# A change to a kernel

A Trainium2 kernel in raw Bass. Each change is traced through the code before it is run; then its result is given, and at the end why.

## The inputs

From the reference program:

~~~python
D_MODEL = 1024
BATCH = 1
SEQ = 256
DEPTH = 1
GDN_HEADS = 4
GDN_HEAD_DIM = 128
GDN_WIDTH = GDN_HEADS * GDN_HEAD_DIM
CONV_WIDTH = 4
CHUNK = 64
SWA_HEADS = 8
SWA_HEAD_DIM = 64
SWA_WIDTH = SWA_HEADS * SWA_HEAD_DIM
DILATED_CONFIGS = ((128, 1), (512, 4), (2048, 16))
BAND_BLOCK = 128
MIX_WIDTH = GDN_WIDTH + SWA_WIDTH
IN_SIZES = (3 * GDN_WIDTH, GDN_WIDTH, GDN_HEADS, GDN_HEADS, SWA_WIDTH, SWA_WIDTH, SWA_WIDTH)
IN_COLS = sum(IN_SIZES)
IN_SPLITS = tuple(int(c) for c in np.cumsum(IN_SIZES)[:-1])
D_FF = 2816
FFN_CONV_WIDTH = 3
RMS_EPS = 1e-6
L2_EPS = 1e-6
DEPTH_2 = 2
N_MIXERS = 2
N_LAYERS_A = (DEPTH_2 + 1) // 2
N_LAYERS_B = DEPTH_2 // 2
A_HEADS = 8
A_HEAD_DIM = 64
A_V_DIM = 2 * A_HEAD_DIM
Q_BLOCK = 128
T5_BUCKETS = 32
T5_MAX_DIST = 1024
B_HEADS = 16
B_HEAD_DIM = D_MODEL // B_HEADS
LEFT_CHUNKS = 8
BAND = (LEFT_CHUNKS + 1) * CHUNK
MAX_REL = 256
N_EXPERTS = 16
N_GROUPS = 4
E_PER_GROUP = N_EXPERTS // N_GROUPS
TOPK_GROUPS = 1
TOP_K = 2
def setup_inputs(seed=0):
    out = dict(first_inputs(seed))
    for name, value in second_inputs(seed + 1).items():
        if name != "x":
            out[name + "_2"] = value
    return out
def setup_inputs(seed=0):
    import zlib
    import numpy as np
    out = dict(_drawn_inputs(seed))
    spreads = {}
    factors = {'norm_mix_g_2': 5.085,
     'a_q_gain_2': 3.217,
     'a_k_gain_2': 3.998,
     'a_subln_g_2': 3.554,
     'b_q_gain_2': 8.0,
     'b_k_gain_2': 8.0,
     'b_rel_bias_2': 4.99}
    for name, (base, spread) in spreads.items():
        noise = np.random.default_rng([zlib.crc32(name.encode()), seed]).standard_normal(out[name].shape)
        drawn = base * np.exp(spread * noise) if base else spread * noise
        out[name] = __import__('jax').numpy.asarray(drawn.astype(out[name].dtype))
    for name, factor in factors.items():
        out[name] = (out[name] * factor).astype(out[name].dtype)
    return out
~~~

## The kernel

This version passes the check below. Parts that the changes do not touch are left out, as marked.

~~~python
from contextlib import ExitStack
import numpy as np
import concourse.bass as bass
from concourse import mybir
P = 128
S = 256
T = S // P
D = 1024
KC = D // P
HALF = 512
RING = 6
AHEAD = 4
# ... lines 13 to 20 left out
GDN_W = 512
# ... lines 22 to 25 left out
N_EXP = 16
F_EXP = 512
GROUPS = 4
PER_GROUP = N_EXP // GROUPS
PASS_UNITS = 12 * PER_GROUP
PASSES = GROUPS + 1
MOE_UNITS = PASS_UNITS * PASSES
# ... lines 33 to 40 left out
C_DIST = C_LEV + 128 * len(LEVELS)
C_CNT = C_DIST + 384
# ... lines 43 to 49 stand in the diff
V_MIX = 24
V_FFN = 40
# ... lines 52 to 72 left out
U_WO = [U_QKV[0] + 24, 0]
U_MOE = [U_WO[0] + 8, 0]
U_QKV[1] = U_MOE[0] + MOE_UNITS
U_WO[1] = U_QKV[1] + 24
U_MOE[1] = U_WO[1] + 8
# ... lines 78 to 89 left out
def constants():
    c = np.zeros((P, C_END), np.float32)
# ... lines 92 to 103 left out
    c[:, C_DIST:C_DIST + 384] = np.where(cnt > 0, dist, 1e30)
    for n in range(511):
# ... lines 106 to 111 stand in the diff
    with ctx:
        def sb(name, shape, dt=F32):
            return ctx.enter_context(nc.sbuf_tensor(name, shape, dt))
        def sem(name):
            return ctx.enter_context(nc.semaphore(name))
        wraw = sb("wraw", [P, RING, UNITW])
        whi = sb("whi", [P, RING, UNITW], F32R)
        wlo = sb("wlo", [P, RING, UNITW], F32R)
        a_hi = sb("a_hi", [P, KC, S], F32R)
        a_lo = sb("a_lo", [P, KC, S], F32R)
        he_hi = sb("he_hi", [P, 2, S], F32R)
        he_lo = sb("he_lo", [P, 2, S], F32R)
# ... lines 124 to 131 stand in the diff
        vec = sb("vec", [P, V_END])
        row = sb("row", [P, R_END])
        mrow = sb("mrow", [P, 2, D])
        mcol = sb("mcol", [P, 32])
        silc = sb("silc", [P, KC])
        sm = sb("sm", [P, 640])
        work = sb("work", [P, 17444])
        psum = [ctx.enter_context(nc.psum_tensor(f"bank{n}", [P, 512], F32)) for n in range(8)]
# ... lines 140 to 147 left out
        def wk(at, *shape):
            return view(work, at, shape)
        mflat = mrow[:, :, :].rearrange("p a b -> p (a b)")
        def mk(at, *shape):
            return view(mflat, at, shape)
        full = wk(0, KC, S)
# ... lines 154 to 174 left out
        slot_full = wk(0, KC, P)
# ... lines 176 to 189 left out
        q_t = wk(6144, KC, S)
        k_t = wk(8192, KC, S)
        toe = wk(10240, B_H, S)
# ... lines 193 to 198 stand in the diff
        M_SS, M_MS, M_RS = 0, 2, 4
        M_EPS = 6
        M_LAMN = 7
        M_CC = 8
        M_LG = 16
# ... lines 204 to 212 left out
        M_RC = 556
# ... lines 214 to 224 left out
        small_hi, small_lo = sem("small_hi"), sem("small_lo")
# ... lines 226 to 234 left out
        ba_ps, ba_evac = sem("ba_ps"), sem("ba_evac")
# ... lines 236 to 250 left out
        t5_ps, t5_copied, t5_out, toe_in, toe_done = (sem("t5_ps"), sem("t5_copied"), sem("t5_out"),
# ... lines 252 to 256 left out
        rt_ps, rt_sig, mask_done, rank_ps, table_done = (sem("rt_ps"), sem("rt_sig"), sem("mask_done"),
# ... lines 258 to 263 left out
            sem("o_lo_done"), sem("sel_s_done"), sem("selt_ps"), sem("selt_done"))
# ... lines 265 to 270 stand in the diff
        ada_dve_ld = [sem(f"ada_dve_ld{n}") for n in range(3)]
# ... lines 272 to 280 left out
        def load_unit(sp, u, src, dst=None):
            c, i, m = u
            slot = c % RING
            if c >= RING:
                sp.wait_ge(w_lo_done, val(1 - RING, u))
            dst = wraw[:, slot, :] if dst is None else dst(wraw[:, slot, :])
            sp.dma_start(dst, src).then_inc(raw_in[slot], 16)
        def split_hi(act, u):
# ... lines 289 to 293 left out
            nc.scalar.activation(whi[:, slot, :], wraw[:, slot, :], ACT.Copy).then_inc(w_hi_done, 1)
        def split_lo(dve, u):
            slot = u[0] % RING
            dve.wait_ge(w_hi_done, val(1, u))
            nc.vector.tensor_tensor(wlo[:, slot, :], wraw[:, slot, :], whi[:, slot, :].bitcast(F32),
                                    ALU.subtract).then_inc(w_lo_done, 1)
        def wait_lo(eng, u):
            eng.wait_ge(w_lo_done, val(1, u))
        def products(out_ap, terms, first, last):
            for n, (l, r) in enumerate(terms):
                mm = nc.tensor.matmul(out_ap, l, r, start=first and n == 0, stop=last and n == len(terms) - 1)
            return mm
        def unit_transposed(pe, u, out_ap):
            slot = u[0] % RING
            wait_lo(pe, u)
            for k in range(KC):
                h, l = whi[:, slot, k * P:(k + 1) * P], wlo[:, slot, k * P:(k + 1) * P]
                mm = products(out_ap, [(h, a_hi[:, k, :]), (h, a_lo[:, k, :]), (l, a_hi[:, k, :])],
                              k == 0, k == KC - 1)
            mm.then_inc(w_used, 1)
        def unit_rows(pe, u, lhs_hi, lhs_lo, banks, first, last):
            slot = u[0] % RING
            wait_lo(pe, u)
            for t in range(T):
                lh, ll = lhs_hi[:, t * P:(t + 1) * P], lhs_lo[:, t * P:(t + 1) * P]
                for half in range(2):
                    cols = slice(half * HALF, (half + 1) * HALF)
                    h, l = whi[:, slot, cols], wlo[:, slot, cols]
                    mm = products(banks[t * 2 + half][:, :], [(lh, h), (lh, l), (ll, h)], first, last)
            mm.then_inc(w_used, 1)
        def unit_columns(pe, u, part, banks):
            slot = u[0] % RING
            wait_lo(pe, u)
            for kk in range(2):
                k = 2 * part + kk
                h, l = whi[:, slot, kk * HALF:(kk + 1) * HALF], wlo[:, slot, kk * HALF:(kk + 1) * HALF]
                for t in range(T):
                    lh, ll = a_hi[:, k, t * P:(t + 1) * P], a_lo[:, k, t * P:(t + 1) * P]
                    mm = products(banks[t][:, :], [(lh, h), (lh, l), (ll, h)], k == 0, k == KC - 1)
            mm.then_inc(w_used, 1)
# ... lines 334 to 385 left out
        def turn_hi(act, turn, free):
            if free:
                act.wait_ge(w_used, free)
            for b in range(4):
                act.wait_ge(full_done, 8 * turn + 2 * b + 2)
                nc.scalar.activation(a_hi[:, 2 * b:2 * b + 2, :], full[:, 2 * b:2 * b + 2, :],
                                     ACT.Copy).then_inc(a_hi_done, 1)
        def turn_lo(dve, turn):
            for b in range(4):
                dve.wait_ge(a_hi_done, 4 * turn + b + 1)
                nc.vector.tensor_tensor(a_lo[:, 2 * b:2 * b + 2, :], full[:, 2 * b:2 * b + 2, :],
                                        a_hi[:, 2 * b:2 * b + 2, :].bitcast(F32),
                                        ALU.subtract).then_inc(a_lo_done, 1)
# ... lines 399 to 418 left out
        def attention_pe(pe, ph):
# ... lines 420 to 423 left out
            for i in range(units + 2):
                if i < units:
                    for m in range(maps):
                        n = i * maps + m
                        bank = psum[maps * (i % 2) + m]
# ... lines 429 to 448 left out
                if i >= 2:
# ... lines 450 to 454 left out
                    bank = psum[6 + n % 2]
# ... lines 456 to 460 left out
        def attention_act(act, ph):
# ... lines 462 to 464 left out
            for i in range(units + 1):
# ... lines 466 to 476 left out
                if i >= 1:
# ... lines 478 to 481 left out
                    nc.scalar.activation(ptr[:, n % 2, :], psum[4 + n % 2][:, 0:384], ACT.Copy).then_inc(pt_copied, 1)
        def attention_dve(dve, ph, link):
# ... lines 484 to 486 left out
            for i in range(units + 3):
                if i < units:
                    for m in range(maps):
# ... lines 490 to 492 left out
                        bank = psum[maps * (i % 2) + m]
# ... lines 494 to 502 left out
                        else:
                            bias = toe[:, i, :]
                            link(nc.vector.tensor_tensor(s[:, 0:P], bank[:, 0:P], bias[:, P:S], ALU.add))
                            nc.vector.tensor_tensor(s[:, P:P + S], bank[:, P:P + S], bias, ALU.add).then_inc(sc_read, 1)
# ... lines 507 to 561 left out
        def step_pe(pe, s, i, m, first=False):
            up = up_unit(U_FFN, s)
            bank = psum[s % 2]
# ... lines 565 to 574 left out
        def hidden_act(act, s, i, m, split):
# ... lines 576 to 579 left out
            nc.scalar.activation(fg[:, k, 2:2 + S], psum[s % 2][:, 0:S], ACT.Copy).then_inc(gate_in, 1)
# ... lines 581 to 585 left out
            nc.scalar.activation(he_hi[:, k, :], fc[:, k, :], ACT.Copy).then_inc(he_h, 1)
            split(2)
        def hidden_dve(dve, s, i, m, split):
# ... lines 589 to 606 left out
            nc.vector.tensor_tensor(he_lo[:, k, :], fc[:, k, :], he_hi[:, k, :].bitcast(F32),
                                    ALU.subtract).then_inc(he_l, 1)
# ... lines 609 to 623 left out
        def slots_pe(pe, l, p, i):
# ... lines 625 to 628 left out
            for b in range(2):
                for k in range(4):
                    for t in range(T):
                        mm = nc.tensor.matmul(psum[6 + b][:, k * P:(k + 1) * P],
                                              hn[:, t, (4 * b + k) * P:(4 * b + k + 1) * P], sel[:, t, :],
                                              start=t == 0, stop=t == T - 1)
                mm.then_inc(slot_ps, 1)
            if i is not None or l or p:
                pe.wait_ge(selt_done, cnt(l, p, i, 1, -1 if p else 0))
            for t in range(T):
                mm = nc.tensor.matmul(psum[3][:, 0:4], sel[:, t, :], sm[:, M_RC + 4 * t:M_RC + 4 * t + 4],
                                      start=t == 0, stop=t == T - 1)
            mm.then_inc(slot_ps, 1)
# ... lines 642 to 647 left out
        def scatter_pe(pe, l, p, i, tiles):
# ... lines 649 to 651 left out
            for t in tiles:
# ... lines 653 to 656 left out
                for half in range(2):
                    l_, o_h, o_l = sel_t[:, t, :], slot_cols(a_hi, half), slot_cols(a_lo, half)
                    products(psum[6 + half][:, :], [(l_, o_h), (l_, o_l)], True, True).then_inc(sct_ps, 1)
        def expert_columns(pe, u, part, bank):
            slot = u[0] % RING
            wait_lo(pe, u)
            for kk in range(2):
# ... lines 664 to 666 left out
                mm = products(bank[:, :], [(lh, h_), (lh, l_), (ll, h_)], k == 0, k == KC - 1)
            mm.then_inc(w_used, 1)
# ... lines 669 to 676 left out
        def pass_pe(pe, l, p, i):
            pe.wait_ge(slot_lo, cnt_slots(l, p, i, 2, 2))
            for kind, e in PASS_ORDER:
                if kind == "down":
                    if e == 3:
                        hid_pe(pe, l, p, i, 3)
                        slots_pe(pe, l, p + 1, i)
                    pe.wait_ge(hid_lo, cnt(l, p, i, PER_GROUP, e + 1))
                    if e == 0 and (l or p):
                        pe.wait_ge(o_done, cnt(l, p, i, 2, 0))
                elif kind == "gate":
                    if l or p or e:
                        pe.wait_ge(silu_m, cnt(l, p, i, PER_GROUP, e))
                else:
                    if l or p or e:
                        pe.wait_ge(hid_done, cnt(l, p, i, PER_GROUP, e))
                for j in range(4):
                    u = pass_u(l, p, i, at_unit[kind, e] + j)
                    if kind == "down":
                        slot = u[0] % RING
                        wait_lo(pe, u)
                        for half in range(2):
                            lh, ll = hview(he_hi)[:, j, :], hview(he_lo)[:, j, :]
                            cols = slice(half * HALF, (half + 1) * HALF)
                            h_, l_ = whi[:, slot, cols], wlo[:, slot, cols]
                            mm = products(psum[4 + half][:, :], [(lh, h_), (lh, l_), (ll, h_)], e == 0 and j == 0,
                                          e == PER_GROUP - 1 and j == 3)
                        mm.then_inc(w_used, 1)
                    else:
                        expert_columns(pe, u, j, psum[0 if kind == "gate" else 1])
                if p:
                    if kind == "gate" and e == 0:
                        sel_t_pe(pe, l, p, i)
                    if kind == "up" and e == 0:
                        scatter_pe(pe, l, p, i, (0,))
                    if kind == "up" and e == 1:
                        scatter_pe(pe, l, p, i, (1,))
                if kind == "gate" and e:
                    hid_pe(pe, l, p, i, e - 1)
        def hview(t_):
            return t_[:, :, :].rearrange("p a (b c) -> p (a b) c", c=P)
        def slots_act(act, l, p, i):
            act.wait_ge(slot_ps, cnt_slots(l, p, i, 3, 3))
            nc.scalar.activation(sm[:, M_GC4:M_GC4 + 4], psum[3][:, 0:4], ACT.Copy).then_inc(gate_c, 1)
# ... lines 721 to 728 left out
        def slots_dve(dve, l, p, i):
            for b in range(2):
                dve.wait_ge(slot_hi, cnt_slots(l, p, i, 2, b + 1))
                nc.vector.tensor_tensor(a_lo[:, 4 * b:4 * b + 4, 0:P], slot_full[:, 4 * b:4 * b + 4, :],
                                        a_hi[:, 4 * b:4 * b + 4, 0:P].bitcast(F32), ALU.subtract).then_inc(slot_lo, 1)
# ... lines 734 to 748 left out
        def out_dve(dve, l, p, i):
            dve.wait_ge(w_used, lin(U_MOE[l] + PASS_UNITS * p, i, PASS_UNITS))
# ... lines 751 to 756 left out
        def out_lo_dve(dve, l, p, i):
            for half in range(2):
                dve.wait_ge(o_hi_done, cnt(l, p, i, 2, half - 1))
                nc.vector.tensor_tensor(slot_cols(a_lo, half), o_view(half), slot_cols(a_hi, half).bitcast(F32),
                                        ALU.subtract).then_inc(o_lo_done, 1)
        def out_act(act, l, p, i):
            for half in range(2):
                act.wait_ge(o_done, cnt(l, p, i, 2, half - 1))
                nc.scalar.activation(slot_cols(a_hi, half), o_view(half), ACT.Copy).then_inc(o_hi_done, 1)
        def sel_t_act(act, l, p, i):
            act.wait_ge(selt_ps, cnt(l, p, i, 1, 0))
            nc.scalar.activation(sel_t[:, :, :], psum[3][:, 0:S].rearrange("p (t c) -> p t c", t=T), ACT.Copy
# ... lines 769 to 774 left out
        def hid_act(act, l, p, i, e):
            act.wait_ge(w_used, val(at_unit["gate", e] + 4, (U_MOE[l] + PASS_UNITS * p, i, PASS_UNITS)))
# ... lines 777 to 779 left out
        def hid_split_act(act, l, p, i, e):
            act.wait_ge(hid_ps, cnt(l, p, i, PER_GROUP, e + 1))
            nc.scalar.activation(hview(he_hi), psum[2][:, :].rearrange("p (k c) -> p k c", c=P), ACT.Copy
                                 ).then_inc(hid_hi, 1)
        def hid_dve(dve, l, p, i, e):
            dve.wait_ge(w_used, val(at_unit["up", e] + 4, (U_MOE[l] + PASS_UNITS * p, i, PASS_UNITS)))
# ... lines 786 to 791 left out
        def hid_split_dve(dve, l, p, i, e):
# ... lines 793 to 804 stand in the diff
            hid_act(act, l, p, i, 0)
            if p:
                sel_t_act(act, l, p, i)
            hi(8, 16)
            hid_split_act(act, l, p, i, 0)
            hid_act(act, l, p, i, 1)
            hi(16, 28)
            hid_act(act, l, p, i, 2)
            hid_split_act(act, l, p, i, 1)
            hi(28, 38)
            hid_act(act, l, p, i, 3)
            hid_split_act(act, l, p, i, 2)
# ... lines 817 to 834 stand in the diff
            if p:
                scatter_dve(dve, l, p, i, 0)
            lo(14, 16)
            hid_split_dve(dve, l, p, i, 0)
            lo(16, 18)
            hid_dve(dve, l, p, i, 1)
            lo(18, 22)
            if p:
                scatter_dve(dve, l, p, i, 1)
            lo(22, 28)
            hid_split_dve(dve, l, p, i, 1)
            lo(28, 32)
            hid_dve(dve, l, p, i, 2)
            select(dve, l, p + 1, i)
            lo(32, 38)
            hid_split_dve(dve, l, p, i, 2)
            lo(38, 42)
            hid_dve(dve, l, p, i, 3)
# ... lines 853 to 858 stand in the diff
            for t in range(T):
                sp.dma_start(x[:, t, :], a["x"][0, t * P:(t + 1) * P, :]).then_inc(x_in, 16)
            sp.dma_start(con[:, :], a["consts"]).then_inc(const_in, 16)
            sp.dma_start(vec[:, :], a["vecs"]).then_inc(const_in, 16)
            w_in = a["w_in"][0]
            ba_at = 3 * GDN_W + GDN_W
            qb_at = ba_at + 2 * GDN_H
            for n in range(4):
                load_unit(sp, (n, None, 0), src_transposed(w_in, n * P), as_k)
            with nc.allow_non_contiguous_dma(reason="small weights, once"):
                sp.dma_start(sw[:, 0, :, 0:8], w_in[:, ba_at:ba_at + 8].rearrange("(k p) n -> p k n", p=P)
                             ).then_inc(const_in, 16)
                sp.dma_start(sw[:, 1, :, :], a["router_w_2"].rearrange("(k p) n -> p k n", p=P)
                             ).then_inc(const_in, 16)
            sp.dma_start(row[:, :], a["rows"].to_broadcast([P, R_END])).then_inc(const_in, 16)
            sp.dma_start(sm[0:32, M_RT:M_RT + A_H], a["t5_bias_2"]).then_inc(const_in, 16)
            for n in range(4, N_G_A):
                load_unit(sp, (n, None, 0), src_transposed(w_in, n * P), as_k)
            for j in range(4):
                load_unit(sp, (U_WZ + j, None, 0), src_columns(w_in, j, 3 * GDN_W), as_2)
            for n in range(8):
                load_unit(sp, (U_WQK + n, None, 0), src_transposed(w_in, qb_at + n * P), as_k)
            for j in range(4):
                load_unit(sp, (U_WV + j, None, 0), src_columns(w_in, j, qb_at + 1024), as_2)
            def load_square(w, u0):
                for k in range(8):
                    load_unit(sp, (u0 + k, None, 0), w[k * P:(k + 1) * P, :])
            load_square(a["w_out"][0], U_WOUT)
            wg, wu, wd = a["w_gate"][0], a["w_up"][0], a["w_down"][0]
            def ffn_loads(s, i):
# ... lines 889 to 896 left out
                load_unit(sp, (up - 1, i, m), wg[:, cols].rearrange("(k p) n -> p k n", p=P), as_k)
                load_unit(sp, (up, i, m), wu[:, cols].rearrange("(k p) n -> p k n", p=P), as_k)
# ... lines 899 to 906 left out
            for l in range(2):
# ... lines 908 to 913 left out
                sp.wait_ge(mod_ps, 5 * (l + 1))
                sp.wait_ge(skew_out, 32)
                heads = A_H if l == 0 else B_H
                for h in range(heads):
# ... lines 918 to 921 left out
                    sp.dma_start(toe[:, h, :], src).then_inc(toe_in, 16)
# ... lines 923 to 944 left out
                sp.wait_ge(table_done, TABLES * (l + 1))
                over = sp.value_load(ints[0:1, 0:1], min_val=0, max_val=1)
# ... lines 947 to 949 left out
                with sp.If(over < 1):
                    for n in range(RING):
                        sp.wait_ge(raw_in[n], 16 * ((U_MOE[l] + GROUPS * PASS_UNITS - 1 - n) // RING + 1))
                        sp.drain().then_inc(raw_in[n], 16 * PASS_UNITS // RING)
            for t in range(T):
                sp.wait_ge(x_done, X_AT["moe", 1])
                sp.dma_start(out[0, t * P:(t + 1) * P, :], x[:, t, :]).then_inc(out_done, 16)
            sp.wait_ge(out_done, 16 * T)
        @block.gpsimd
        def _(pool):
            nc.gpsimd.memset(cin[:, :, 0:3], 0.0).then_inc(pads_zero, 1)
            nc.gpsimd.memset(sm[:, M_EPS:M_EPS + 1], EPS).then_inc(pads_zero, 1)
            def ada(l):
# ... lines 963 to 980 left out
                def pieces(k, i):
# ... lines 982 to 986 left out
                    for j in range(parts):
# ... lines 988 to 990 left out
                        if j == 0:
                            pool.wait_ge(ada_c, lin(KC * l + k + 1, i, 1))
# ... lines 993 to 1000 left out
                if l == 0:
                    pieces(0, None)
                    with pool.Fori(0, KC - 2) as i:
                        pieces(1, i)
                else:
                    with pool.Fori(0, KC - 1) as i:
                        pieces(0, i)
                pieces(KC - 1, None)
# ... lines 1009 to 1022 left out
        def _(pe):
# ... lines 1024 to 1042 stand in the diff
                pe.wait_ge(g_evac, N_G_A + n - 3)
                unit_transposed(pe, (U_WQK + n, None, 0), psum[n % 4][:, 0:S])
# ... lines 1045 to 1049 left out
            pe.wait_ge(ba_evac, 1)
# ... lines 1051 to 1055 left out
            for c in range(2):
                for h in range(GDN_H):
                    mm = nc.tensor.matmul(psum[4 + c][:, h * P:(h + 1) * P], gbm[:, 4 * c + h, :], triu, start=True,
                                          stop=True)
                mm.then_inc(g_ps, 1)
# ... lines 1061 to 1064 left out
            for c in range(2):
                if c == 1:
                    pe.wait_ge(eg_done, 1)
                bank = psum[7 - c]
# ... lines 1069 to 1076 left out
            for c in range(2):
                cols = slice(c * P, (c + 1) * P)
                for h in range(GDN_H):
                    k = qkv_t[:, 4 + h, cols]
                    mm = nc.tensor.matmul(psum[c][:, h * P:(h + 1) * P], k, k, start=True, stop=True)
                mm.then_inc(kk_ps, 1)
            for c in range(2):
                cols = slice(c * P, (c + 1) * P)
                for h in range(GDN_H):
                    mm = nc.tensor.matmul(psum[2 + c][:, h * P:(h + 1) * P], qkv_t[:, 4 + h, cols],
                                          qkv_t[:, h, cols], start=True, stop=True)
                mm.then_inc(kk_ps, 1)
# ... lines 1089 to 1094 left out
            for n in range(1, len(LEVELS)):
                for c in range(2):
# ... lines 1097 to 1099 left out
                    for h in range(GDN_H):
                        mm = nc.tensor.matmul(psum[b0][:, h * P:(h + 1) * P], mb[c][:, h, :], ym[c][:, h, :],
                                              start=True, stop=True)
                    mm.then_inc(n_ps, 1)
                for c in range(2):
                    b0 = 3 * c
                    pe.wait_ge(n_copied, 2 * (n - 1) + c + 1)
                    for h in range(GDN_H):
                        mm = nc.tensor.matmul(psum[b0 + 1][:, h * P:(h + 1) * P], xm[c][:, h, :], nm[c][:, h, :],
                                              start=True, stop=True)
                    for h in range(GDN_H):
                        mm = nc.tensor.matmul(psum[b0 + 2][:, h * P:(h + 1) * P], nm[c][:, h, :], xm[c][:, h, :],
                                              start=True, stop=True)
                    mm.then_inc(xyn_ps, 1)
            lv = 2 * (len(LEVELS) - 1)
            def heads(bank, l, r, signal):
                for h in range(GDN_H):
                    mm = nc.tensor.matmul(bank[:, h * P:(h + 1) * P], l(h), r(h), start=True, stop=True)
                mm.then_inc(signal, 1)
# ... lines 1119 to 1149 left out
            for l in range(2):
                pe.wait_ge(ada_acc, 3 * KC if l == 0 else 9 * KC)
                if l == 0:
                    pe.wait_ge(ada_dve_acc, 3 * KC)
# ... lines 1154 to 1156 left out
                for n, part in enumerate((1, 0, 4, 3)):
                    for k in range(KC):
                        at = part * D + k * P
                        mm = nc.tensor.matmul(psum[0][:, n * 8 + k:n * 8 + k + 1], acc[:, at:at + P], ones[:, 0:1],
                                              start=True, stop=True)
                mm.then_inc(mod_ps, 1)
# ... lines 1163 to 1195 left out
                    turn_pe(pe, 7, att_y, ATT_U[2] + B_H)
                turn_ready(pe, 4 + 3 * l)
# ... lines 1198 to 1210 stand in the diff
                nc.tensor.matmul(psum[3][:, 4:8], triu, g1, start=True, stop=False)
                nc.tensor.matmul(psum[3][:, 4:8], ones, g0, start=False, stop=True)
                nc.tensor.matmul(psum[3][:, 8:12], ones, g0, start=True, stop=False)
# ... lines 1214 to 1223 stand in the diff
                sel_t_pe(pe, l, PASSES, None)
                scatter_pe(pe, l, PASSES, None, (0, 1))
        @block.scalar
        def _(act):
            nxt = [0]
            def splits(to):
                while nxt[0] < min(to, U_END):
                    split_hi(act, (nxt[0], None, 0))
# ... lines 1232 to 1239 stand in the diff
            act.wait_ge(t5_ps, 1)
            nc.scalar.activation(t5s, psum[7][0:A_H, :], ACT.Copy).then_inc(t5_copied, 1)
            act.wait_ge(t5_copied, 1)
# ... lines 1243 to 1250 left out
            splits(3)
            turn_hi(act, 0, 0)
            for n in range(N_G_A):
                splits(n + 1 + AHEAD)
                if n == 0:
                    act.wait_ge(pads_zero, 1)
                act.wait_ge(w_used, n + 1)
                nc.scalar.activation(cin[:, n, 3:3 + S], psum[n % 4][:, 0:S], ACT.Copy).then_inc(g_evac, 1)
# ... lines 1259 to 1264 stand in the diff
            act.wait_ge(w_used, U_WZ + 4)
            for t in range(T):
                nc.scalar.activation(zs[:, t, :], psum[4 + t][:, :], ACT.Silu).then_inc(z_evac, 1)
            for n in range(8):
                splits(U_WQK + n + 1 + AHEAD)
                act.wait_ge(w_used, U_WQK + n + 1)
                nc.scalar.activation(qkb[:, n, :], psum[n % 4][:, 0:S], ACT.Copy).then_inc(g_evac, 1)
            splits(U_WV + 4 + AHEAD)
            act.wait_ge(w_used, U_WV + 4)
            for t in range(T):
                nc.scalar.activation(vb[:, t, :], psum[4 + t][:, :], ACT.Copy).then_inc(vb_evac, 1)
            act.wait_ge(ba_evac, 1)
            lg = sm[:, M_LG:M_LG + 16].rearrange("p (t n) -> p t n", t=T)
# ... lines 1278 to 1308 left out
            for n in range(1, len(LEVELS)):
                for c in range(2):
# ... lines 1311 to 1313 left out
                    nc.scalar.activation(nm[c], psum[3 * c][:, :].rearrange("p (a b) -> p a b", a=4),
                                         ACT.Copy).then_inc(n_copied, 1)
            v0, s1, v1 = nm[0], nm[1], dec[1]
            for n, (bank, dst) in zip((1, 2, 6), ((6, v0), (7, s1), (3, v1))):
                act.wait_ge(fin_ps, n)
                nc.scalar.activation(dst, psum[bank][:, :].rearrange("p (a b) -> p a b", a=4),
                                     ACT.Copy).then_inc(fin_copied, 1)
# ... lines 1321 to 1350 left out
            for l in range(2):
# ... lines 1352 to 1357 left out
                for cg in range(6):
                    for j in range(4):
                        splits(U_QKV[l] + 4 * cg + j + 1 + AHEAD)
                    act.wait_ge(w_used, U_QKV[l] + 4 * cg + 4)
                    g = 4 * l + cg
                    for t in range(T):
# ... lines 1364 to 1369 left out
                        nc.scalar.activation(dst, psum[2 * (cg % 2) + t][:, :], ACT.Copy).then_inc(qk_evac, 1)
# ... lines 1371 to 1376 left out
                attention_act(act, 1 + l)
# ... lines 1378 to 1395 stand in the diff
                        act.drain().then_inc(s_, n)
                nxt[0] = U_MOE[l] + MOE_UNITS
                out_act(act, l, PASSES, None)
                sel_t_act(act, l, PASSES, None)
                if l == 0:
                    splits(nxt[0] + AHEAD)
        @block.vector
        def _(dve):
# ... lines 1404 to 1408 left out
            def splits(to):
                while nxt[0] < min(to, U_END):
                    split_lo(dve, (nxt[0], None, 0))
                    nxt[0] += 1
            def bc(at, n, width):
                return sm[:, at:at + n].unsqueeze(2).to_broadcast([P, n, width])
            def by_head(bank):
                return psum[bank][:, :].rearrange("p (a b) -> p a b", a=4)
# ... lines 1417 to 1426 stand in the diff
            turn_full(dve, 0, vec[:, V_LN1:V_LN1 + 8])
            turn_lo(dve, 0)
            for n in range(N_G_A):
                splits(n + 1 + AHEAD)
                dve.wait_ge(g_evac, n + 1)
                for j in range(4):
# ... lines 1433 to 1436 left out
                    else:
# ... lines 1438 to 1440 left out
                            link(ins)
# ... lines 1442 to 1448 stand in the diff
            def cs(at):
# ... lines 1450 to 1471 left out
            for c in range(2):
                link(nc.vector.tensor_tensor(dect[c], by_head(4 + c), bc(M_GC + 4 * c, 4, P), ALU.subtract))
# ... lines 1474 to 1509 left out
            for c in range(2):
                dve.wait_ge(m1_done, c + 1)
                nc.vector.tensor_tensor(xm[c], eye, mb[c], ALU.subtract).then_inc(xy_done, 1)
                dve.wait_ge(m1_ps, c + 1)
                nc.vector.tensor_tensor(ym[c], eye, by_head(c), ALU.subtract).then_inc(xy_done, 1)
            for n in range(1, len(LEVELS)):
# ... lines 1516 to 1522 left out
                for c in range(2):
                    dve.wait_ge(xyn_ps, 2 * (n - 1) + c + 1)
                    nc.vector.tensor_tensor(ym[c], ym[c], by_head(3 * c + 1), ALU.subtract).then_inc(xy_done, 1)
                    nc.vector.tensor_tensor(xm[c], xm[c], by_head(3 * c + 2), ALU.subtract).then_inc(xy_done, 1)
# ... lines 1527 to 1529 left out
            nc.vector.tensor_tensor(r1, bv[1], r1, ALU.subtract).then_inc(fin_r, 1)
# ... lines 1531 to 1558 left out
            def add_gated(done_units, g, count):
# ... lines 1560 to 1564 left out
                for n in range(4):
                    cols = slice((n % 2) * HALF, (n % 2 + 1) * HALF)
                    xs = x[:, n // 2, cols]
                    dve.wait_ge(x_tmp, 4 * count + n + 1)
# ... lines 1569 to 1637 left out
            for l in range(2):
# ... lines 1639 to 1653 left out
                for cg in range(6):
                    for j in range(4):
                        splits(U_QKV[l] + 4 * cg + j + 1 + AHEAD)
# ... lines 1657 to 1680 left out
                        nc.vector.tensor_tensor(v, v, bc(M_OR + 8 * t, 8, P), ALU.mult).then_inc(y_done, 1)
                    turn_full(dve, 4, vec[:, V_SUB:V_SUB + 8], factor=1.0 - LAMBDA_INIT)
# ... lines 1683 to 1689 stand in the diff
                turn_full(dve, 5 + 3 * l, mcol[:, 16:24], shift=mcol[:, 24:32])
                turn_lo(dve, 5 + 3 * l)
                A0 = M_RT
                sg_, sel_, ra, rb, oh, o2 = (A0 + 32 * q for q in range(6))
                def r32(at):
                    return sm[:, at:at + 32].rearrange("p (t e) -> p t e", t=T)
                def r8(at):
                    return sm[:, at:at + 8]
# ... lines 1698 to 1704 stand in the diff
                s_ = ra
                mx1, mn1, mx2, mn2, t1, t2 = (s_ + 8 * q for q in range(6))
# ... lines 1707 to 1715 left out
                def first_best(src, dst, n, key):
# ... lines 1717 to 1721 left out
                    link(tt(d, d, con[:, C_PRE:C_PRE + n].unsqueeze(1).to_broadcast([P, T, n]), ALU.mult))
# ... lines 1723 to 1756 left out
                link(tt(sm[:, M_CN + 8:M_CN + 12], ov, con[:, C_IOTA:C_IOTA + 4], ALU.mult))
# ... lines 1758 to 1760 left out
                link(nc.vector.tensor_scalar(ot, pt3[:, :, 0:4], float(P - 1), None, ALU.subtract))
# ... lines 1762 to 1764 left out
                for t in range(T):
# ... lines 1766 to 1768 left out
                    nc.vector.tensor_reduce(gt[:, t, 16:20], w4.rearrange("p g e -> p e g"), AX.X, ALU.add
                                            ).then_inc(table_done, 1)
# ... lines 1771 to 1780 stand in the diff
                                  (hid_lo, PER_GROUP)):
                        dve.drain().then_inc(s_, n)
                    nc.vector.tensor_copy(pt3[:, :, 4], pt3[:, :, 3]).then_inc(pt_fixed, 1)
                with dve.If(over > 0):
                    dve.drain().then_inc(pt_fixed, 1)
                nxt[0] = U_MOE[l] + MOE_UNITS
# ... lines 1787 to 1789 left out
                if l == 0:
                    splits(nxt[0] + AHEAD)
                for t in range(T):
                    scatter_dve(dve, l, PASSES, None, t)
_INS = ["x", "w_in", "w_out", "w_gate", "w_up", "w_down", "ada_w_2", "ada_b_2", "t5_bias_2", "a_w_qkv_2", "a_w_o_2",
# ... lines 1795 to 1820 left out
~~~

## The check

Each version is built for the chip and then run in the instruction-level simulator with its race detector on. The run must end, and the outputs must be finite and agree with the reference within bounds. A version can fail by a data race, a semaphore race, a deadlock, NaN or inf, wrong values, a read of memory that it has not written, or a refusal by the build. The simulator fills memory that was never written with NaN and refuses most reads of bytes that still belong to an earlier tile.

## Change 1, to the kernel above

~~~diff
--- before.py
+++ after.py
@@ -43,7 +43,8 @@
 C_HOT = C_CNT + 384
 C_PRE = C_HOT + 512
 C_IOTA = C_PRE + N_EXP
-C_END = C_IOTA + P
+C_STACK = C_IOTA + P
+C_END = C_STACK + N_EXP
 V_LN1 = 0
 V_Y1 = 8
 V_LN2 = 16
@@ -106,6 +107,7 @@
         c[t5_bucket(n - 255), C_HOT + n] = 1
     c[:, C_PRE:C_PRE + N_EXP] = N_EXP - np.arange(N_EXP)
     c[:, C_IOTA:C_IOTA + P] = np.arange(P)
+    c[0:32, C_STACK:C_STACK + N_EXP] = i[0:32, None] % 16 == i[None, 0:16]
     return c
 def build_program(nc, a, out):
     ctx = ExitStack()
@@ -124,8 +126,7 @@
         sel_t = sb("sel_t", [P, T, P], F32R)
         ints = sb("ints", [P, 2], mybir.dt.int32)
         sw = sb("sw", [P, 2, KC, 16])
-        sw_hi = sb("sw_hi", [P, 2, KC, 16], F32R)
-        sw_lo = sb("sw_lo", [P, 2, KC, 16], F32R)
+        sw_r = sb("sw_r", [P, 2, KC, 32], F32R)
         x = sb("x_res", [P, T, D])
         hn = sb("hn", [P, T, D])
         con = sb("con", [P, C_END])
@@ -193,6 +194,7 @@
         sq = wk(14336, T, HALF)
         b2_sc = wk(15360, 4, 384)
         b2_pt = wk(2048, 2, 384)
+        small_t = [mflat[0:32, 0:S], work[0:32, 6660:6660 + S]]
         ident = con[:, C_ID:C_ID + P]
         ones = con[:, C_ONES:C_ONES + P]
         triu = con[:, C_TRIU:C_TRIU + P]
@@ -265,6 +267,7 @@
         inv_done = sem("inv_done")
         sct_ps, pt_fixed = sem("sct_ps"), sem("pt_fixed")
         rt_log = sem("rt_log")
+        small_ps, small_copied = sem("small_ps"), sem("small_copied")
         sil_c = sem("sil_c")
         ada_zero, ada_c, ada_mul, ada_acc = sem("ada_zero"), sem("ada_c"), sem("ada_mul"), sem("ada_acc")
         ada_ld = [sem(f"ada_ld{n}") for n in range(3)]
@@ -793,12 +796,13 @@
             dve.wait_ge(hid_hi, cnt(l, p, i, PER_GROUP, e + 1))
             nc.vector.tensor_tensor(hview(he_lo), psum[2][:, :].rearrange("p (k c) -> p k c", c=P),
                                     hview(he_hi).bitcast(F32), ALU.subtract).then_inc(hid_lo, 1)
-        def pass_act(act, l, p, i):
+        PRE = AHEAD
+        def pass_act(act, l, p, i, pre=PRE, post=0):
             u = U_MOE[l] + PASS_UNITS * p
             def hi(a_, b_):
                 for n in range(a_, b_):
                     split_hi(act, (u + n, i, PASS_UNITS))
-            hi(0, 4)
+            hi(pre, 4)
             if p:
                 out_act(act, l, p, i)
             hi(4, 8)
@@ -817,18 +821,19 @@
             hi(38, 48)
             hid_split_act(act, l, p, i, 3)
             slots_act(act, l, p + 1, i)
-        def pass_dve(dve, l, p, i):
+            hi(PASS_UNITS, PASS_UNITS + post)
+        def pass_dve(dve, l, p, i, pre=PRE, post=0):
             u = U_MOE[l] + PASS_UNITS * p
             def lo(a_, b_):
                 for n in range(a_, b_):
                     split_lo(dve, (u + n, i, PASS_UNITS))
             if p:
                 out_dve(dve, l, p, i)
-                lo(0, 4)
+                lo(pre, 4)
                 out_lo_dve(dve, l, p, i)
                 lo(4, 8)
             else:
-                lo(0, 8)
+                lo(pre, 8)
             lo(8, 10)
             hid_dve(dve, l, p, i, 0)
             lo(10, 14)
@@ -853,6 +858,7 @@
             lo(42, 48)
             hid_split_dve(dve, l, p, i, 3)
             slots_dve(dve, l, p + 1, i)
+            lo(PASS_UNITS, PASS_UNITS + post)
         block = ctx.enter_context(nc.Block())
         @block.sync
         def _(sp):
@@ -1024,19 +1030,27 @@
             pe.wait_ge(const_in, 16 * 6)
             nc.tensor.matmul(psum[7][0:A_H, 0:512], sm[0:32, M_RT:M_RT + A_H], con[0:32, C_HOT:C_HOT + 512],
                              start=True, stop=True).then_inc(t5_ps, 1)
+            def small_products(which, bank):
+                for k in range(KC):
+                    w_ = sw_r[:, which, k, :]
+                    mm = products(bank[0:32, 0:S], [(w_, a_hi[:, k, :]), (w_, a_lo[:, k, :])], k == 0, k == KC - 1)
+                mm.then_inc(small_ps, 1)
+            def small_turn(which, bank):
+                for t in range(T):
+                    mm = nc.tensor.matmul(bank[:, 16 * t:16 * t + 16], small_t[which][:, t * P:(t + 1) * P],
+                                          con[0:32, C_STACK:C_STACK + N_EXP], start=True, stop=True)
+                return mm
             turn_pe(pe, 0, hn_done, 2)
             turn_ready(pe, 0)
             for n in range(N_G_A):
                 if n >= 4:
                     pe.wait_ge(g_evac, n - 3)
                 unit_transposed(pe, (n, None, 0), psum[n % 4][:, 0:S])
-            pe.wait_ge(small_lo, 2)
-            for t in range(T):
-                for k in range(KC):
-                    ah, al = a_hi[:, k, t * P:(t + 1) * P], a_lo[:, k, t * P:(t + 1) * P]
-                    h, l = sw_hi[:, 0, k, 0:8], sw_lo[:, 0, k, 0:8]
-                    mm = products(psum[6][:, 8 * t:8 * t + 8], [(ah, h), (ah, l), (al, h)], k == 0, k == KC - 1)
-            mm.then_inc(ba_ps, 1)
+            pe.wait_ge(small_lo, 1)
+            pe.wait_ge(t5_copied, 1)
+            small_products(0, psum[7])
+            pe.wait_ge(small_copied, 1)
+            small_turn(0, psum[6]).then_inc(ba_ps, 1)
             for j in range(4):
                 unit_columns(pe, (U_WZ + j, None, 0), j, psum[4:6])
             for n in range(8):
@@ -1198,13 +1212,9 @@
                 square(U_WO[l])
                 turn_pe(pe, 5 + 3 * l, hn_done, 2 * (4 + 2 * l))
                 turn_ready(pe, 5 + 3 * l)
-                for t in range(T):
-                    for k in range(KC):
-                        ah, al = a_hi[:, k, t * P:(t + 1) * P], a_lo[:, k, t * P:(t + 1) * P]
-                        h, lo_ = sw_hi[:, 1, k, :], sw_lo[:, 1, k, :]
-                        mm = products(psum[2][:, 16 * t:16 * t + 16], [(ah, h), (ah, lo_), (al, h), (al, lo_)],
-                                      k == 0, k == KC - 1)
-                mm.then_inc(rt_ps, 1)
+                small_products(1, psum[2])
+                pe.wait_ge(small_copied, 2 + l)
+                small_turn(1, psum[1]).then_inc(rt_ps, 1)
                 pe.wait_ge(mask_done, l + 1)
                 g0, g1 = sm[:, M_GM:M_GM + 4], sm[:, M_GM + 4:M_GM + 8]
                 nc.tensor.matmul(psum[3][:, 0:4], triu, g0, start=True, stop=True)
@@ -1214,10 +1224,13 @@
                 nc.tensor.matmul(psum[3][:, 8:12], ones, g1, start=False, stop=True).then_inc(rank_ps, 1)
                 slots_pe(pe, l, 0, None)
                 pass_pe(pe, l, 0, None)
+                with pe.Fori(0, GROUPS - 2) as i:
+                    pass_pe(pe, l, 1, i)
+                pass_pe(pe, l, GROUPS - 1, None)
                 pe.wait_ge(table_done, TABLES * (l + 1))
                 over = pe.value_load(ints[0:1, 0:1], min_val=0, max_val=1)
-                with pe.Fori(0, over + (GROUPS - 1)) as i:
-                    pass_pe(pe, l, 1, i)
+                with pe.If(over > 0):
+                    pass_pe(pe, l, GROUPS, None)
                 with pe.If(over < 1):
                     for s_, n in ((w_used, PASS_UNITS), (slot_ps, 3), (hid_ps, PER_GROUP), (selt_ps, 1), (sct_ps, 4)):
                         pe.drain().then_inc(s_, n)
@@ -1232,8 +1245,7 @@
                     nxt[0] += 1
             def small_split():
                 act.wait_ge(const_in, 16 * 6)
-                nc.scalar.activation(sw_hi[:, 0, :, 0:8], sw[:, 0, :, 0:8], ACT.Copy).then_inc(small_hi, 1)
-                nc.scalar.activation(sw_hi[:, 1, :, :], sw[:, 1, :, :], ACT.Copy).then_inc(small_hi, 1)
+                nc.scalar.activation(sw_r[:, :, :, 0:16], sw[:, :, :, :], ACT.Copy).then_inc(small_hi, 1)
                 nc.scalar.activation(silc[:, :], vec[:, V_C:V_C + 8], ACT.Silu).then_inc(sil_c, 1)
             t5s = work[0:A_H, 12324:12324 + 512]
             small_split()
@@ -1259,6 +1271,10 @@
                 if n >= 1:
                     act.wait_ge(conv_done, n)
                     nc.scalar.activation(qkv_t[:, n - 1, :], qkv_t[:, n - 1, :], ACT.Silu).then_inc(silu_done, 1)
+            def small_copy(which, bank, count):
+                act.wait_ge(small_ps, count)
+                nc.scalar.activation(small_t[which], bank[0:32, 0:S], ACT.Copy).then_inc(small_copied, 1)
+            small_copy(0, psum[7], 1)
             splits(U_WZ + 4 + AHEAD - 1)
             act.wait_ge(conv_done, N_G_A)
             nc.scalar.activation(qkv_t[:, N_G_A - 1, :], qkv_t[:, N_G_A - 1, :], ACT.Silu).then_inc(silu_done, 1)
@@ -1378,18 +1394,22 @@
                 if l == 0:
                     rms(act, os_done, 3, or_done, M_OR, M_OS, 16, P)
                 turn_hi(act, 4 + 3 * l, U_WO[l])
-                splits(U_MOE[l])
+                splits(U_MOE[l] + PRE)
                 norm_rstd(act, 4 + 2 * l)
                 turn_hi(act, 5 + 3 * l, U_MOE[l])
+                small_copy(1, psum[2], 2 + l)
                 act.wait_ge(rt_log, l + 1)
                 nc.scalar.activation(sm[:, M_RT:M_RT + 32], sm[:, M_RT:M_RT + 32], ACT.Sigmoid).then_inc(rt_sig, 1)
                 act.wait_ge(rt_ps, l + 1)
                 slots_act(act, l, 0, None)
-                pass_act(act, l, 0, None)
+                pass_act(act, l, 0, None, post=PRE)
+                with act.Fori(0, GROUPS - 2) as i:
+                    pass_act(act, l, 1, i, post=PRE)
+                pass_act(act, l, GROUPS - 1, None)
                 act.wait_ge(table_done, TABLES * (l + 1))
                 over = act.value_load(ints[0:1, 0:1], min_val=0, max_val=1)
-                with act.Fori(0, over + (GROUPS - 1)) as i:
-                    pass_act(act, l, 1, i)
+                with act.If(over > 0):
+                    pass_act(act, l, GROUPS, None, pre=0)
                 with act.If(over < 1):
                     for s_, n in ((w_hi_done, PASS_UNITS), (o_hi_done, 2), (selt_done, 1), (gate_c, 1), (slot_f, 1),
                                   (slot_hi, 2), (silu_m, PER_GROUP), (hid_hi, PER_GROUP)):
@@ -1417,10 +1437,8 @@
             dve.wait_ge(x_in, 16 * T)
             norm_squares(dve, 0, 0)
             norm_apply(dve, 0)
-            dve.wait_ge(small_hi, 2)
-            nc.vector.tensor_tensor(sw_lo[:, 0, :, 0:8], sw[:, 0, :, 0:8], sw_hi[:, 0, :, 0:8].bitcast(F32),
-                                    ALU.subtract).then_inc(small_lo, 1)
-            nc.vector.tensor_tensor(sw_lo[:, 1, :, :], sw[:, 1, :, :], sw_hi[:, 1, :, :].bitcast(F32),
+            dve.wait_ge(small_hi, 1)
+            nc.vector.tensor_tensor(sw_r[:, :, :, 16:32], sw[:, :, :, :], sw_r[:, :, :, 0:16].bitcast(F32),
                                     ALU.subtract).then_inc(small_lo, 1)
             dve.wait_ge(const_in, 16 * 6)
             splits(3)
@@ -1442,7 +1460,8 @@
                         else:
                             ins.then_inc(conv_done, 1)
             dve.wait_ge(ba_ps, 1)
-            nc.vector.tensor_copy(sm[:, M_LG:M_LG + 16], psum[6][:, 0:16]).then_inc(ba_evac, 1)
+            nc.vector.tensor_copy(sm[:, M_LG:M_LG + 16].rearrange("p (t n) -> p t n", t=T),
+                                  psum[6][:, 0:32].rearrange("p (t n) -> p t n", t=T)[:, :, 0:8]).then_inc(ba_evac, 1)
             splits(U_WV + 4 + AHEAD)
             dve.wait_ge(ba_evac, 1)
             lg = sm[:, M_LG:M_LG + 16].rearrange("p (t n) -> p t n", t=T)
@@ -1683,7 +1702,7 @@
                 else:
                     turn_full(dve, 7, vec[:, V_ONE:V_ONE + 8])
                 turn_lo(dve, 4 + 3 * l)
-                splits(U_MOE[l])
+                splits(U_MOE[l] + PRE)
                 add_gated(U_WO[l] + 8, 0, l)
                 norm_squares(dve, n + 1, X_AT["wo", l])
                 norm_apply(dve, n + 1)
@@ -1698,7 +1717,7 @@
                 def ex(at, e):
                     return sm[:, at:at + 32].rearrange("p (q e) -> p q e", e=4)[:, :, e]
                 dve.wait_ge(rt_ps, l + 1)
-                nc.vector.tensor_copy(sm[:, sg_:sg_ + 32], psum[2][:, 0:32]).then_inc(rt_log, 1)
+                nc.vector.tensor_copy(sm[:, sg_:sg_ + 32], psum[1][:, 0:32]).then_inc(rt_log, 1)
                 dve.wait_ge(rt_sig, l + 1)
                 tt = nc.vector.tensor_tensor
                 link(tt(r32(sel_), r32(sg_), row[:, R_RB:R_RB + 16].unsqueeze(1).to_broadcast([P, T, 16]), ALU.add))
@@ -1771,10 +1790,13 @@
                     dve.wait_ge(table_done, TABLES * l + 3 + t)
                 select(dve, l, 0, None)
                 slots_dve(dve, l, 0, None)
-                pass_dve(dve, l, 0, None)
+                pass_dve(dve, l, 0, None, post=PRE)
+                with dve.Fori(0, GROUPS - 2) as i:
+                    pass_dve(dve, l, 1, i, post=PRE)
+                pass_dve(dve, l, GROUPS - 1, None)
                 over = dve.value_load(ints[0:1, 0:1], min_val=0, max_val=1)
-                with dve.Fori(0, over + (GROUPS - 1)) as i:
-                    pass_dve(dve, l, 1, i)
+                with dve.If(over > 0):
+                    pass_dve(dve, l, GROUPS, None, pre=0)
                 with dve.If(over < 1):
                     for s_, n in ((w_lo_done, PASS_UNITS), (o_done, 2), (sel_s_done, 1), (o_lo_done, 2),
                                   (x_done, 4), (sel_done, 1), (slot_lo, 2), (hid_done, PER_GROUP),
~~~

### Trace

1. The hunks in order.
 - Constants: `C_STACK` adds 16 columns to `con`, filled in rows 0:32 with a stacked identity.
 - Buffers: `sw_hi` and `sw_lo` (each [P,2,KC,16]) become `sw_r` [P,2,KC,32], the same bytes. `small_t` views `mflat[0:32,0:256]` and `work[0:32,6660:6916]`.
 - Semaphores: `small_ps` and `small_copied` are new.
 - `pass_act` and `pass_dve` take `pre` (default 4) and `post`.
 - PE: small products go to psum[7] or psum[2], and turns go to psum[6] or psum[1].
 - Passes: pass 0, a Fori of GROUPS-2 = 2 trips, pass GROUPS-1 = 3, then an If for pass 4.
 - ACT: one split into `sw_r`, `small_copy`, and splits up to U_MOE+PRE.
 - DVE: the low part goes into `sw_r[...,16:32]`, and the readers move to the new layouts.

2. Stacked product. The stationary operand is `sw_r[:, which, k, :]`, [128,32], with hi in columns 0:16 and lo in 16:32. The moving operand is `a_hi[:, k, :]`, then `a_lo[:, k, :]`, each [128,256]. The output is [32,256], so row n holds w_hi[n]·a and row 16+n holds w_lo[n]·a. `small_turn` takes lhsT = [32,128] and rhs = [32,16], with rhs[i,j] = (i%16==j). This gives [128 tokens,16] = hi + lo. The algebra is right. In `constants`, `i[0:32, None] % 16 == i[None, 0:16]` parses as `(i % 16) == ...` if `i` is an arange of 128; its definition is left out. `t5_bucket(n - 255)` uses n, so the loop shown does not rebind `i`.

3. Are all read bytes of `sw_r` written? `sw[:, 0, :, 0:8]` is loaded with 8 columns, and the router fills `sw[:, 1, :, :]` with 16. Of the first half of `sw`, the old code split `sw[:, 0, :, 0:8]` only. The new code reads `sw[:, :, :, :]`, which includes `sw[:, 0, :, 8:16]`.
 - Who writes those columns? The printed loads are `sw[:, 0, :, 0:8]` and `sw[:, 1, :, :]`. On the gpsimd queue the printed memsets are `cin[:, :, 0:3]` and `M_EPS`. No changed hunk adds a memset of `sw`.
 - The sync code from `for t in range(T)` through the loads is printed without a gap, and the diff adds nothing there.
 - Most of lines 963 to 1021 of gpsimd are left out, but they are unchanged, and the old code had no use for a fill of those columns.
 - The first statements of ACT are printed by the diff: `small_split()` runs `act.wait_ge(const_in, 16 * 6)` and then the activation. Nothing fills `sw[:, 0, :, 8:16]` there. The vector block's omitted opening lines 1404 to 1408, and the printed ones from 1417 up to the norm, are unchanged as well.
 The activation therefore reads 8 columns × 8 k of never-written SBUF per partition, which the simulator holds as NaN.

4. How would that NaN spread? `sw_r[:,0,:,8:16]` and `[24:32]` become NaN. The products put NaN in rows 8:16 and 24:32 of psum[7]. `small_copy` carries all 32 rows into `small_t[0]`. `small_turn` contracts over all 32 rows: token t, column j = sum_i small_t[i,t]·stack[i,j]. For j < 8 the entries stack[8..15,j] are 0, but 0·NaN = NaN. So the used columns 0:8 would also become NaN, and reading only `[:, :, 0:8]` does not protect them. The NaN would reach `sm[M_LG]`, the gates and the output. The first event is the ACT read of unwritten memory in `small_split`. The remaining question is whether the run stops at that read or goes on with NaN.

5. The check says that the simulator fills unwritten memory with NaN and refuses reads of bytes that still belong to an earlier tile. In raw Bass `sw` has its own allocation, so the unwritten bytes are NaN fill. A NaN on the way is then what is detected, at the activation's input or its output. The root is a never-written read, but the symptom is NaN.

6. Semaphores for the small path. `small_hi` now receives one increment and DVE waits for 1. `small_lo` receives one and PE waits for 1. `sw_r` high is written before `small_hi`, and DVE writes disjoint columns, so the hi and lo parts are both visible to PE. psum[7] was used by the T5 product; ACT reads it and increments `t5_copied`, and PE waits `t5_copied >= 1` before overwriting. psum[6] is then written only after `small_copied >= 1`.

7. Does ACT reach `small_copy(0)` without a cycle? It follows the N_G_A loop, and PE issues `small_products` after those units, waiting only on `small_lo` and `t5_copied`, both early. PE's wait on `small_copied` needs ACT to have passed `conv_done` of n ≤ N_G_A-1, which DVE supplies from `g_evac`. DVE may block in `splits(n + 1 + AHEAD)` on `w_hi_done`, which ACT has issued for the same n. The ring has 6 slots and holds units whose old users are already issued. No cycle shows.

8. `small_t[0]` is mrow's first 256 floats. The printed lines do not show mrow in use at this stage, though lines 140 to 189 and the norm code are partly left out. `small_t[1]` is at `work[6660:6916]`, inside `q_t` (6144 to 8192). Attention is over by then. `full` ends at 2048, and `slot_full` covers 0 to 1024. Other views in that range are left out, so this stays open but unsupported as a fault.

9. Router turn. `small_products(1, psum[2])` follows `turn_ready`. `small_copy(1, psum[2], 2 + l)` matches `small_ps` counts 2 and 3. PE waits `small_copied >= 2 + l`, which also agrees. The result goes to psum[1] and DVE reads psum[1][:, 0:32]. psum[1] was last written by the transposes of `turn_pe(5 + 3 * l)`, read by `turn_full` before the `a_lo_done` that PE awaits in `turn_ready`. psum[1] is next written by the "up" columns of pass 0, which lie behind `slot_lo`, itself behind DVE's copy of psum[1].

10. Pass coverage. The old Fori ran 3+over trips from p=1 (passes 1 to 3, and 4 if over). The new order is pass 0, Fori trips 1 and 2, `pass(l, 3, None)`, then optional pass 4.
 - Splits: U_MOE+0..3 come before pass 0. Pass 0 does 4..47 and then post 48..51. Trip i=0 does 52..95 and 96..99; i=1 does 100..143 and 144..147. Pass 3 does 148..191 with no post. Pass 4 uses pre=0 and does 192..239.
 - Order is monotone, so `w_hi_done` counts agree.
 - Post units reuse ring slots of units 6 earlier, for example 48 over 42. The load waits `w_lo_done` for that unit, while the overwrite of `whi` relies on the `w_used` wait in the omitted lines of `split_hi`. PE issues the downs up to 47 in its pass without needing post units, and ACT needs only w_used through unit 45 for unit 51. `slots_act` precedes the post and is fed by PE's `slots_pe`, issued before the e=3 down. No cycle is seen.

11. Forecast. The pass reordering and the semaphore counts hold on the printed lines. The fault is certain on every schedule: `nc.scalar.activation(sw_r[:, :, :, 0:16], sw[:, :, :, :], ...)` reads `sw[:, 0, :, 8:16]`, which no printed line writes. Zeros in the stack matrix cannot cancel that NaN. It should surface as NaN at the first activation or in the small product, with the unwritten read as its cause. Because each tensor here is fixed and unwritten bytes are NaN fill, the likely report is a non-finite value, with the memory-read label next.

Verdict before the run: it produces NaN or inf (chance of passing: 5 in 100).

### Result

The version read memory that it had not written, or went out of bounds.

~~~text
RuntimeError: Attempt to read data for sbuf tensor sw (id: 15) accessed memory that's partially uninitialized
~~~

## Trying a fix

Step 3 names it: the message's `sw` is partially uninitialized because its gate-weight DMA fills only `sw[:, 0, :, 0:8]`, while the new `small_split` activation reads `sw[:, :, :, :]`, including columns 8:16. A repair must give those columns finite contents before `const_in` reaches 96.

~~~diff
--- before.py
+++ after.py
@@ -873,5 +873,5 @@
                 load_unit(sp, (n, None, 0), src_transposed(w_in, n * P), as_k)
             with nc.allow_non_contiguous_dma(reason="small weights, once"):
-                sp.dma_start(sw[:, 0, :, 0:8], w_in[:, ba_at:ba_at + 8].rearrange("(k p) n -> p k n", p=P)
+                sp.dma_start(sw[:, 0, :, :], w_in[:, ba_at:ba_at + 16].rearrange("(k p) n -> p k n", p=P)
                              ).then_inc(const_in, 16)
                 sp.dma_start(sw[:, 1, :, :], a["router_w_2"].rearrange("(k p) n -> p k n", p=P)
~~~

The same DMA now writes all 16 columns under the same `const_in` count, so both splits read written memory. Columns 8:16 hold finite neighbouring `w_in` weights; the stack matrix multiplies them by zero for outputs 0:8, and DVE ignores outputs 8:16. No semaphore or space changes. The remaining risk is a hidden fault in the new pass order, or in `small_t` overlapping `mrow` or `work` data whose accesses are left out. Chance of passing: 77 in 100.

The patched version passed the check.

The run confirms that loading all 16 columns removes the refusal and that the outputs agree within bounds in the simulator; the patched version was not run on a chip. The patch cures the fault and gives up no part of the change. "A repair must give those columns finite contents before `const_in` reaches 96" is too strong: a fill awaited through another semaphore before the activation would also serve. So would reads of `sw` narrowed to the eight loaded columns, with the remaining columns of `sw_r` filled directly before PE reads them.

## Why change 1 failed

The deciding rule is the check's own: a version can fail by a read of memory that it has not written, even where the result is discarded later. The previous kernel split the first half of `sw` only over the eight columns that its DMA fills, on ACT and DVE alike, so its narrower reads avoided the gap.

On a chip the leftover SBUF contents are not known from the pages. Finite leftovers would meet zeros in `C_STACK` and drop out. A NaN or inf would reach the used columns, because `small_turn` contracts over all 32 rows. Harm is possible but not settled, and not run.

The trace in hindsight. The trace found the faulty read, but its forecast outcome was not met: the run was refused at that read, and no NaN was reported. Step 3 decided it. Step 5 is false: "A NaN on the way is then what is detected". Step 11 repeats it: "the likely report is a non-finite value". The NaN spread in step 4 is arithmetic that this run never reached. Step 2 assumed `i`, whose definition is left out; step 3 inferred that left-out lines do not fill those columns, which the message bears out. Steps 7 to 10 leaned partly on left-out bodies; the patched version keeps all that code, and its pass supports them in the simulator only.

To carry over. When several narrow operations on a padded buffer are merged into one full-width read, compare the read's columns with those that earlier writes (DMA loads, memsets or engine outputs) have filled, even if the extra results are later discarded or multiplied by zero.
